# A change to a kernel

A Trainium2 kernel in Tile. Each change is traced through the code before it is run; then its result is given, and at the end why.

## The inputs

From the reference program:

~~~python
D_MODEL = 1024
BATCH = 1
SEQ = 256
DEPTH = 1
DEC_BATCH = 1
DEC_SEQ = 2048
PAST_LEN = 128
GRID_W = 64
WIN_ROWS = 8
WIN_COLS = 16
NA_HEADS = 8
NA_HEAD_DIM = D_MODEL // 16
NA_WIDTH = NA_HEADS * NA_HEAD_DIM
F_GROUPS = 8
F_GROUP_DIM = D_MODEL // 16
F_WIDTH = F_GROUPS * F_GROUP_DIM
MIX_WIDTH = NA_WIDTH + F_WIDTH
IN_WIDTH = 4 * NA_WIDTH + 2 * F_WIDTH
Q_BLOCK_COLS = 16
N_COL_BLOCKS = GRID_W // Q_BLOCK_COLS
K_SLAB_COLS = 2 * Q_BLOCK_COLS
RMS_EPS = 1e-6
NEG_INF = -1e30
kernel_name = 'hybrid_na_fourier_encoder'
_drawn_inputs = setup_inputs
def setup_inputs(seed: int = 0) -> dict:
    key = jax.random.key(seed)
    ks = jax.random.split(key, 12)
    f32 = jnp.float32
    nrm = lambda k, shp: jax.random.normal(k, shp, f32)
    return {
        'x_prompt': nrm(ks[0], (BATCH, SEQ, D_MODEL)),
        'x_sample': nrm(ks[1], (DEC_BATCH, DEC_SEQ, D_MODEL)),
        'w_in': nrm(ks[2], (DEPTH, D_MODEL, IN_WIDTH)) * D_MODEL ** -0.5,
        'rpb': nrm(ks[3], (DEPTH, NA_HEADS, 2 * WIN_ROWS - 1, 2 * WIN_COLS - 1)) * 0.5,
        'w_fourier': nrm(ks[4], (DEPTH, F_WIDTH, F_WIDTH)) * F_WIDTH ** -0.5,
        'b_fourier': nrm(ks[5], (DEPTH, F_WIDTH)) * 0.01,
        'g_pre': 1.0 + 0.1 * nrm(ks[6], (DEPTH, D_MODEL)),
        'g_na': 1.0 + 0.1 * nrm(ks[7], (DEPTH, NA_WIDTH)),
        'g_f': 1.0 + 0.1 * nrm(ks[8], (DEPTH, F_WIDTH)),
        'w_out': nrm(ks[9], (DEPTH, MIX_WIDTH, D_MODEL)) * MIX_WIDTH ** -0.5,
        'g_post': 1.0 + 0.1 * nrm(ks[10], (DEPTH, D_MODEL)),
    }
def setup_inputs(seed=0):
    import zlib
    import numpy as np
    out = dict(_drawn_inputs(seed))
    spreads = {}
    factors = {'b_fourier': 7.811}
    for name, (base, spread) in spreads.items():
        noise = np.random.default_rng([zlib.crc32(name.encode()), seed]).standard_normal(out[name].shape)
        drawn = base * np.exp(spread * noise) if base else spread * noise
        out[name] = __import__('jax').numpy.asarray(drawn.astype(out[name].dtype))
    for name, factor in factors.items():
        out[name] = (out[name] * factor).astype(out[name].dtype)
    return out
~~~

## The kernel

This version passes the check below. Parts that the changes do not touch are left out, as marked.

~~~python
from collections import deque
from contextlib import ExitStack
import numpy as np
import concourse.bacc as bacc
import concourse.bass as bass
import concourse.tile as tile
from concourse import mybir
from concourse.bass_utils import run_bass_kernel_spmd
F32 = mybir.dt.float32
F32R = mybir.dt.float32r
AF = mybir.ActivationFunctionType
ALU = mybir.AluOpType
PSUM = bass.MemoryType.PSUM
DRAM = bass.MemoryType.DRAM
TP, TS = 256, 2048
T = TP + TS
D = 1024
KC = 8
NA = 512
EPS = 1e-6
# ... lines 21 to 26 stand in the diff
YS = 0
FN = 4
YB = 3
# ... lines 30 to 36 stand in the diff
WB = 2
EB = 3
MEND = 59
SQ = 288
MJ = 0
SJ = 1
LASTN = 3
TD = 6
MAN = {mybir.EngineType.Activation, mybir.EngineType.DVE, mybir.EngineType.Pool, mybir.EngineType.SP}
def constants():
    c = {}
    c["ident"] = np.eye(128, dtype=np.float32)
    n1 = np.arange(128)
    f1 = np.zeros((128, 128))
# ... lines 51 to 57 stand in the diff
    for g in range(16):
        for kl in range(4):
            k1 = 4 * g + kl
            for k2 in range(16):
                if k1:
                    k = k1 + 128 * k2
                elif k2 < 8:
                    k = 128 * k2
                else:
                    k = 64 + 128 * (k2 - 8)
                co = np.cos(2 * np.pi * ((n2 * k) % 2048) / 2048) * nrm
                si = np.sin(2 * np.pi * ((n2 * k) % 2048) / 2048) * nrm
                ca = k2 * 4 + kl
                cb = 64 + ca
                r0 = (kl * 2) * 16 + n2
                r1 = (kl * 2 + 1) * 16 + n2
                if k1:
                    d[r0, g, ca] = co
                    d[r1, g, ca] = -si
# ... lines 77 to 84 left out
    dn[:16, 0] = ((-1.0) ** n2) * nrm
    c["dnyq"] = dn
# ... lines 87 to 89 left out
    f256 = np.concatenate([np.cos(ang), np.sin(ang)], axis=1) / np.sqrt(256 * 64)
    c["f256"] = f256.reshape(4, 2, 32, 258).transpose(0, 2, 1, 3).reshape(128, 2, 258)
    f = np.arange(64)
    sl = np.arange(32)
    cs = np.zeros((128, 2, 64))
    c32 = np.zeros((128, 4, 96))
    for b in range(2):
        rows, cols = slice(64 * b, 64 * b + 64), slice(32 * b, 32 * b + 32)
        ang = 2 * np.pi * ((f[:, None] * sl[None, :]) % 64) / 64
        cs[rows, 0, cols] = np.cos(ang)
        cs[rows, 1, cols] = np.where(sl == 0, 0.0, np.sin(ang))
        for x in range(4):
            for r in range(3):
                c32[rows, x, 32 * r + 4 * (2 * x + b)] = (-1.0) ** f
    c["cs"] = cs
    c["c32"] = c32
    cm = np.zeros((128, 2, 40))
    for p in range(128):
        cc = 31 - p % 32
        for b in range(2):
            qc = 32 * b + cc
            ws = min(max(qc - 8, 0), 48)
            kc = 24 * b + np.arange(40)
            cm[p, b] = np.where((kc >= ws) & (kc < ws + 16), 0.0, BIG)
    c["cmask"] = cm.reshape(128, 80)
    rm = np.zeros((128, 11))
    for p in range(128):
        rr = p // 32
        i = np.arange(11)
        rm[p] = np.where((i - rr >= 0) & (i - rr < 8), 0.0, BIG)
    c["rmask"] = rm
    return {k: np.ascontiguousarray(v.astype(np.float32)) for k, v in c.items()}
def layout(inp):
# ... lines 123 to 129 stand in the diff
    a["wz"] = np.stack([m[:, :, h * 128:(h + 1) * 128].transpose(1, 0, 2) for m in (zf, za, k, q) for h in range(4)])
    rpb = inp["rpb"][0]
    rp = np.zeros((4, 8, 12, 79), rpb.dtype)
    for rr in range(4):
        rp[rr, :, :, 24:55] = rpb[:, 3 - rr:15 - rr, :]
    cols = np.arange(32)[:, None] + np.arange(40)[None, :]
    tt = np.stack([rp[:, :, :, cols + s] for s in (8, 0)])
    a["tt"] = tt.reshape(2, 4, 4, 2, 12, 32, 40).transpose(2, 1, 5, 0, 3, 4, 6).reshape(4, 128, 2, 2, 480)
    a["wf"] = inp["w_fourier"][0].reshape(4, 128, 512).transpose(1, 0, 2)
    a["bf"] = inp["b_fourier"][0].reshape(4, 128).T
    a["gpre"] = inp["g_pre"][0].reshape(KC, 128).T
    a["gmix"] = np.concatenate([inp["g_na"][0], inp["g_f"][0]]).reshape(8, 128).T
    a["wo"] = inp["w_out"][0].reshape(2, 4, 128, D)
    a["gpost"] = inp["g_post"][0].reshape(1, D)
    return {k: np.ascontiguousarray(v) for k, v in a.items()}
def pbc(ap, n=128):
    return bass.AP(tensor=ap.tensor, offset=ap.offset, ap=[[0, n]] + [list(d) for d in ap.ap[1:]])
def newton(nc, y, s, t):
    if y.shape[-1] == 1:
        nc.vector.scalar_tensor_tensor(out=t, in0=y, scalar=s, in1=y, op0=ALU.mult, op1=ALU.mult)
    else:
# ... lines 151 to 165 stand in the diff
    nc.tensor.matmul(out, ll, rh, start=False, stop=last)
def build(tc, A, O):
    nc = tc.nc
    es = ExitStack()
    es.enter_context(tc.manual_schedule(engines={mybir.EngineType.PE}))
    cst = es.enter_context(tc.tile_pool(name="cst", bufs=1))
    dr = es.enter_context(tc.tile_pool(name="dr", bufs=1, space=DRAM))
    qD = dr.tile([4, 128, T], F32, name="qD")
    kD = dr.tile([4, 128, T], F32, name="kD")
    vD = dr.tile([2, 36, 32, 512], F32, name="vD")
# ... lines 176 to 183 stand in the diff
    ident = cst.tile([128, 128], F32, name="ident")
    ones = cst.tile([128, 1], F32, name="ones")
    nc.vector.memset(ones, 1.0)
# ... lines 187 to 197 stand in the diff
    cm = cst.tile([128, 2, 40], F32, name="cm")
    rmask = cst.tile([128, 11], F32, name="rmask")
    pf = ExitStack()
    gp = es.enter_context(tc.tile_pool(name="gp", bufs=NG))
    ph = ExitStack()
    hp = ph.enter_context(tc.tile_pool(name="hp", bufs=1))
    st = ph.enter_context(tc.tile_pool(name="st", bufs=2))
    ps = es.enter_context(tc.tile_pool(name="ps", bufs=3, space=PSUM))
    mmc = [0]
    def mmt(n):
# ... lines 208 to 350 stand in the diff
        mm3(nc, pz, f1h, f1l, uh, ul, True, True)
# ... lines 352 to 363 stand in the diff
            o = st.tile([128, 512], F32, tag="f", name="uo", bufs=3)
# ... lines 365 to 444 stand in the diff
        r = []
        for j in range(2):
            z = gt([128, 2, 512], F32, "zg")
            for i in range(2):
                g8 = (gq * 4 + 2 * j + i) * 8
                nc.sync.dma_start(z[:, i, :], ZD[g8:g8 + 8].rearrange("o n c -> (o n) c"))
            r += [z[:, 0, :], z[:, 1, :]]
        return r
    def load_d(j):
        return load([128, 8, 128], A["d2"][:, 8 * j:8 * j + 8, :], "d2")
    zgs = [load_z(0)]
    d2 = [load_d(0)]
    zgs.append(load_z(1))
    d2.append(load_d(1))
    ph.close()
    kp = es.enter_context(tc.tile_pool(name="kp", bufs=2, side="right"))
    tp = es.enter_context(tc.tile_pool(name="tp", bufs=1, side="right"))
    jl = es.enter_context(tc.tile_pool(name="jl", bufs=3, side="right"))
    pq_ = ExitStack()
    sqp = pq_.enter_context(tc.tile_pool(name="sqp", bufs=1, side="right"))
    sqs = sqp.tile([128, T], F32, name="sqs")
    ab = pf.enter_context(tc.tile_pool(name="ab", bufs=1))
    ptb = [ps.tile([128, 512], F32, tag="t", name="ptb", bufs=2) for i in range(2)]
    for x in ptb:
        nc.vector.memset(x, 0.0)
    pg = ExitStack()
    sm = pg.enter_context(tc.tile_pool(name="smF", bufs=1))
    f256 = sm.tile([128, 2, 258], F32, name="f256")
    nc.sync.dma_start(f256, A["f256"])
# ... lines 474 to 476 left out
    nc.sync.dma_start(cs2, A["cs"])
    c32 = sm.tile([128, 4, 96], F32, name="c32")
    nc.sync.dma_start(c32, A["c32"])
    wf = sm.tile([128, 4, 512], F32, name="wf")
    nc.sync.dma_start(wf, A["wf"])
    AB = []
    for m in range(2):
        AB.append([ab.tile([128, 2, NCOL], F32R, name=f"ab{x}{m}") for x in "hl"])
    a32 = ab.tile([96, NCOL], F32R, name="a32")
    AC = [[x[:, c % 2] for x in AB[c // 2]] for c in range(4)]
    def split_ps(dh, dl, src):
        nc.scalar.copy(dh, src)
        nc.vector.tensor_tensor(out=dl, in0=src, in1=dh.bitcast(F32), op=ALU.subtract)
    def dft(p, c, pairs):
        sts = [(p[32 * r:32 * r + 32], slice(256, 512, 8)) for r in range(3)] if c == 4 else \
            [(p, slice(c * 128, c * 128 + 128))]
        for out, cols in sts:
            for x, (z, d) in enumerate(pairs):
                nc.tensor.matmul(out, z[:, cols], d, start=x == 0, stop=x == len(pairs) - 1)
    def split_ab(c, view, p):
        if c < 4:
            split_ps(view(AC[c][0]), view(AC[c][1]), p)
        else:
            nc.scalar.copy(view(a32), p)
            lo = view(a32[64:96])
            nc.vector.tensor_tensor(out=lo, in0=p[64:96], in1=lo.bitcast(F32), op=ALU.subtract)
    def stage2(gq, zg, c):
# ... lines 504 to 506 left out
        p = ps.tile([np_, 4, 64], F32, tag="c" if x else "b", name="pab", bufs=1 if x else 2)
# ... lines 508 to 511 left out
        if gq == 0:
            p = ps.tile([np_, 1], F32, tag="a", name="pny")
            dft(p, c, [(zg[0], dnyq[:, m:m + 1])])
            split_ab(c, lambda a: a[:, 1024:1025], p)
        if gq == 2:
            p = ps.tile([np_, 129], F32, tag="a", name="pup")
# ... lines 518 to 521 left out
    def pq(m):
        h = gt([128, 2, 512], F32R, "pqh")
        l = gt([128, 2, 512], F32R, "pql")
        for c in range(2):
            p = ps.tile([128, 512], F32, tag="a", name="ppq")
# ... lines 527 to 529 left out
        PQ.append((h, l))
    def pq32():
        p = ps.tile([96, 512], F32, tag="a", name="ppq")
        for c in range(4):
            nc.tensor.matmul(p, c32[:, c], wf[:, c], start=c == 0, stop=c == 3)
        nc.scalar.copy(w32, p)
        nc.vector.tensor_tensor(out=w32[32:64], in0=p[32:64], in1=w32[32:64].bitcast(F32), op=ALU.subtract)
    for gq in range(4):
        for c in range(5):
            stage2(gq, zgs[gq], c)
        if gq < 2:
            zgs.append(load_z(gq + 2))
# ... lines 542 to 545 left out
    pg.close()
    KQ = T // 4
    def load_k(pr):
        kh = kp.tile([128, T], F32R, tag="kh", name="kh")
        kl = kp.tile([128, T], F32R, tag="kl", name="kl")
        return kh, kl
    def fetch_k(kk, pr, x):
        ts = slice(x * (T // 2), (x + 1) * (T // 2))
        nc.sync.dma_start(kk[1][:, ts].bitcast(F32), kD[pr, :, ts])
    def split_k(kk, x):
        ts = slice(x * KQ, (x + 1) * KQ)
        nc.scalar.copy(kk[0][:, ts], kk[1][:, ts].bitcast(F32))
        nc.gpsimd.tensor_tensor(out=kk[1][:, ts], in0=kk[1][:, ts].bitcast(F32), in1=kk[0][:, ts].bitcast(F32),
                                op=ALU.subtract)
    def load_t(pr):
        tt = tp.tile([128, 2, 2, 480], F32, tag="tt", name="tt")
        return tt, [(tt, A["tt"][pr])]
    def mask_t(tt, b, h):
        v = tt[:, b, h].rearrange("p (i x) -> p i x", x=40)
        nc.gpsimd.tensor_tensor(out=v, in0=cm[:, b].unsqueeze(1).to_broadcast([128, 12, 40]), in1=v,
                                op=ALU.subtract)
    def mask_i(ti, tt, b, h):
        nc.gpsimd.tensor_tensor(out=ti[:, b, h].rearrange("p (i x) -> p i x", x=40),
                                in0=tt[:, b, h, :440].rearrange("p (i x) -> p i x", x=40),
                                in1=rmask.unsqueeze(2).to_broadcast([128, 11, 40]), op=ALU.add)
    vmain = {}
    def get_v(pr, key):
        if (pr, key) not in vmain:
            t = jl.tile([128, 2, 128], F32, tag="vm", name="vm", bufs=6)
            blk = key % 9
            nc.sync.dma_start(t, vD[:, 4 * blk:4 * blk + 4, :, pr * 128:pr * 128 + 128]
                              .rearrange("b r c e -> (r c) b e"))
            vmain[pr, key] = t
        return vmain[pr, key]
    def units_of(pr):
        units = []
        for rb in ORDER:
            if rb == 0:
                g = dict(k0=0, nr=4, t0=4, blks=[0])
            elif rb == 1:
                g = dict(k0=4, nr=8, t0=4, blks=[1, 2])
            elif rb == 8:
                g = dict(k0=28, nr=8, t0=0, blks=[7 + 9, 8 + 9])
            else:
                g = dict(k0=4 * rb - 4, nr=11, t0=0, blks=[rb - 1, rb, rb + 1])
            g["rb"] = rb
            g["pr"] = pr
            for b in range(2):
                units.append((g, b))
        return units
    def prep(g):
        rb, pr = g["rb"], g["pr"]
        cs = slice(pr * 128, pr * 128 + 128)
        ts = slice(rb * 256, rb * 256 + 256)
        qh = jl.tile([128, 256], F32R, tag="qh", name="qh", bufs=3)
        ql = jl.tile([128, 256], F32R, tag="ql", name="ql", bufs=3)
        nc.sync.dma_start(ql.bitcast(F32), qD[pr, :, ts])
        g["qh"], g["ql"] = qh, ql
        g["v"] = [get_v(pr, x) for x in g["blks"]]
        ve = jl.tile([88, 2, 128], F32, tag="ve", name="ve", bufs=3)
        for b in range(2):
            c0 = 0 if b == 0 else 24
            nc.sync.dma_start(ve[:8 * g["nr"], b, :], vD[1 - b, g["k0"]:g["k0"] + g["nr"], c0:c0 + 8, cs])
        g["ve"] = ve
        za = jl.tile([128, 256], F32, tag="za", name="za", bufs=3)
        nc.sync.dma_start(za, zD[1, cs, ts])
        g["za"] = za
    def split_q(g):
        qh, ql = g["qh"], g["ql"]
        nc.scalar.copy(qh, ql.bitcast(F32))
        nc.gpsimd.tensor_tensor(out=ql, in0=ql.bitcast(F32), in1=qh.bitcast(F32), op=ALU.subtract)
    U = [units_of(pr) for pr in range(4)]
# ... lines 618 to 632 left out
    wo1 = [[gt([128, 2, 512], F32R, "wo1") for c in range(4)] for n in range(2)]
    for n in range(2):
        for c in range(4):
            nc.sync.dma_start(wo1[n][c].bitcast(F32),
                              woD[1, :, c, :, n * 512:n * 512 + 512].rearrange("x p d -> p x d"))
    prep(U[0][4][0])
    split_q(U[0][0][0])
    pg = ExitStack()
    sm = pg.enter_context(tc.tile_pool(name="smY", bufs=2))
    sqy = pq_.enter_context(tc.tile_pool(name="sqy", bufs=1, side="right"))
    y0 = sqy.tile([128, 2, 4, 128], F32, name="y0")
    fn = []
    for e in range(4):
        Y = sqy.tile([128, T], F32, tag="Y", name="Y", bufs=2)
        for ti in (2, 0, 1):
            n = 386 if ti == 2 else 384
            cs = slice(384 * ti, 384 * ti + n)
            p1 = ps.tile([128, 512], F32, tag="a", name="py1")
            p2 = ps.tile([128, 512], F32, tag="b", name="py2", bufs=2)
            es_ = slice(e * 128, e * 128 + 128)
            for m, p in ((0, p1), (1, p2)):
                if m == 0:
                    nc.tensor.matmul(p[:, :n], w32[:, es_], a32[:, cs], start=True, stop=False)
                for c in range(2):
                    mm3(nc, p[:, :n], PQ[m][0][:, c, es_], PQ[m][1][:, c, es_],
                        AB[m][0][:, c, cs], AB[m][1][:, c, cs], m == 1 and c == 0, c == 1)
            t1 = sm.tile([128, 386], F32, tag="t1", name="t1", bufs=3)
            nc.scalar.activation(t1[:, :n], p1[:, :n], AF.Identity, bias=bfs[:, e:e + 1])
            def comb(out, sl, op, view=None):
                a, b = t1[:, sl], p2[:, sl]
                if view is not None:
                    a, b = view(a), view(b)
                nc.vector.tensor_tensor(out=out, in0=a, in1=b, op=op)
# ... lines 666 to 669 left out
            Y3 = Y[:, TP:].rearrange("p (k l) -> p k l", l=128)
            comb(Y3[:, k20:k20 + nk, l0:64], slice(0, nk * 64), ALU.subtract, lambda a: v3(a)[:, :, l0:64])
            kend = 15 - k20 - nk
            comb(Y3[:, 15 - k20:kend if kend >= 0 else None:-1, 127:64:-1], slice(0, nk * 64), ALU.add,
                 lambda a: v3(a)[:, :, 1:64])
            Yt = Y[:, TP:].rearrange("p (k l) -> p k l", l=64)
            col = lambda a: a.rearrange("p (k l) -> p k l", l=64)[:, :, 0:1]
            if ti == 0:
                comb(Yt[:, 30:20:-2, 0:1], slice(64, 384), ALU.add, col)
            elif ti == 1:
                comb(Yt[:, 12:16:2, 0:1], slice(0, 128), ALU.subtract, col)
                comb(Yt[:, 20:16:-2, 0:1], slice(0, 128), ALU.add, col)
                comb(Yt[:, 1:9:2, 0:1], slice(128, 384), ALU.subtract, col)
                comb(Yt[:, 31:23:-2, 0:1], slice(128, 384), ALU.add, col)
            else:
                comb(Yt[:, 9:17:2, 0:1], slice(0, 256), ALU.subtract, col)
                comb(Yt[:, 23:15:-2, 0:1], slice(0, 256), ALU.add, col)
                comb(Y[:, TP + 1024:TP + 1025], slice(256, 257), ALU.subtract)
                comb(Y[:, 0:129], slice(257, 386), ALU.subtract)
                comb(Y[:, 255:128:-1], slice(258, 385), ALU.add)
                nc.sync.dma_start(yD[1, e, :, :TP], Y[:, :TP])
            if e == 3 and ti == 2:
                sq = sm.tile([128, SQ], F32, tag="sqf", name="sqf", bufs=2)
                nc.scalar.activation(sq[:, :TP], Y[:, :TP], AF.Square)
                nc.vector.tensor_tensor(out=sqs[:, :TP], in0=sqs[:, :TP], in1=sq[:, :TP], op=ALU.add)
                nc.gpsimd.tensor_tensor(out=y0[:, 0, 3], in0=Y[:, :128], in1=y0[:, 1, 3], op=ALU.mult)
            if e == 2 and ti == 2:
                nc.sync.dma_start(y0[:, 0, :3], yD[1, :3, :, :128].rearrange("c p t -> p c t"))
                nc.sync.dma_start(y0[:, 1], zD[0, :, :128].rearrange("(c p) t -> p c t", p=128))
# ... lines 699 to 707 left out
        for i in range(T // SQ):
            ts = slice(i * SQ, i * SQ + SQ)
            if e == 0:
                nc.scalar.activation(sqs[:, ts], Y[:, ts], AF.Square)
            elif e < 3:
                sq = sm.tile([128, SQ], F32, tag="sqf", name="sqf", bufs=2)
# ... lines 714 to 719 left out
    order.enter_context(tc.manual_schedule(engines=MAN))
    pt = ExitStack()
    jp = pt.enter_context(tc.tile_pool(name="jp", bufs=2))
    sm = pt.enter_context(tc.tile_pool(name="smA", bufs=2))
# ... lines 724 to 727 left out
    def f_norm(j):
        if j == 0:
            fn.append(ps.tile([128, 18], F32, tag="a", name="pfn", bufs=3))
# ... lines 731 to 734 left out
    tiles = [{"t": t, "half": 1} for t in range(18)]
# ... lines 736 to 740 left out
    def ys_load(d):
        t, half = d["t"], d["half"]
        ts = slice(t * 128, t * 128 + 128)
# ... lines 744 to 747 left out
        d["raw"] = sm.tile([128, 4, 128], F32, tag="yr", name="yr")
# ... lines 749 to 754 left out
            nc.gpsimd.tensor_tensor(out=d["raw"], in0=d["raw"], in1=d["z"], op=ALU.mult)
# ... lines 756 to 761 left out
        nc.vector.tensor_tensor(out=l[:, :n], in0=d["raw"][:, :n], in1=h[:, :n].bitcast(F32), op=ALU.subtract)
        if "last" in d:
            ys_last(d)
    def ys_last(d):
        h, l, src = d["h"], d["l"], d["last"]
# ... lines 767 to 797 left out
    def a_evac(d, n, p):
# ... lines 799 to 802 left out
        of, xt, sa = d["of"], d["xt"], d["sa"]
# ... lines 804 to 817 left out
    def last_piece(d):
        t = d["t"]
        tr = slice(t * 128, t * 128 + 128)
        of, xt, sa = d["of"], d["xt"], d["sa"]
# ... lines 822 to 843 left out
        nc.scalar.activation(y, l, AF.Exp, scale=-0.5)
# ... lines 845 to 850 left out
    def a_out(d, x):
        t = d["t"]
        tr = slice(t * 128, t * 128 + 128)
        of, xt, sa = d["of"], d["xt"], d["sa"]
# ... lines 855 to 863 left out
    man = [False]
# ... lines 865 to 899 left out
    def fill(k):
        while k > 0:
            if not cur:
# ... lines 903 to 923 left out
                cur.append([d, n, 0, ps.tile([128, 512], F32, tag="a" if x else "b", name="po", bufs=3 if x else 2)])
            d, n, j, p = cur[0]
            half, t = d["half"], d["t"]
# ... lines 927 to 957 left out
    def scores(u):
# ... lines 959 to 961 left out
        kk = [k.rearrange("p (r c) -> p r c", c=64) for k in KK[u["pr"]]]
# ... lines 963 to 972 left out
        for h in range(2):
# ... lines 974 to 977 left out
            nc.scalar.activation(w[:, h, :n], w[:, h, :n], AF.Exp, bias=m[:, h:h + 1], scale=-1.0,
                                 accum_out=m[:, 2 + h:3 + h])
# ... lines 980 to 1015 left out
    def pv(u):
        g, b, pr = u["g"], u["b"], u["pr"]
# ... lines 1018 to 1026 left out
        ts = slice(rb * 256, rb * 256 + 256)
# ... lines 1028 to 1035 left out
        else:
            sq = jp.tile([128, 4, 32], F32, tag="sqa", name="sqa", bufs=2)
# ... lines 1038 to 1050 left out
    NU = len(UU) // 4
    WO = []
    KK = {0: knext}
    TT, TI = {0: ttn}, {0: tin}
    sq3 = sqy.tile([128, T], F32, tag="Y", name="sq3", bufs=2)
    for s in range(len(UU) + LAG + 2):
        pr, i = divmod(s, NU)
# ... lines 1058 to 1096 left out
        if pr == 0 and FN - 4 <= i < FN - 1:
            ts = slice(TP + (i + 4 - FN) * 683, min(TP + (i + 5 - FN) * 683, T))
            nc.scalar.activation(sq3[:, ts], Y[:, ts], AF.Square)
        if pr == 0 and FN - 3 <= i < FN:
            ts = slice(TP + (i + 3 - FN) * 683, min(TP + (i + 4 - FN) * 683, T))
# ... lines 1102 to 1122 left out
        if 0 < pr < 4 and i in (1, 2, 3, 4):
            if i == 1:
                TI[pr] = tp.tile([128, 2, 2, 440], F32, tag="ti", name="ti")
# ... lines 1126 to 1130 left out
    order.enter_context(tc.manual_schedule(engines=MAN))
    man[0] = True
# ... lines 1133 to 1138 left out
def kernel(**inputs):
    arrays = {**layout({k: np.asarray(v) for k, v in inputs.items()}), **constants()}
    nc = bacc.Bacc("TRN2", target_bir_lowering=False, num_devices=1, dynamic_dma_scratch_size=1024)
    A = {k: nc.dram_tensor(k, v.shape, mybir.dt.from_np(v.dtype), kind="ExternalInput").ap()
# ... lines 1143 to 1149 left out
~~~

## The check

Each version is built for the chip and then run in the instruction-level simulator with its race detector on. The run must end, and the outputs must be finite and agree with the reference within bounds. A version can fail by a data race, a semaphore race, a deadlock, NaN or inf, wrong values, a read of memory that it has not written, or a refusal by the build. The simulator fills memory that was never written with NaN and refuses most reads of bytes that still belong to an earlier tile. Tile gives a tile its slot at its first write; tiles of one tag take their slots in the order in which the code first writes them, while other ready work may be reordered; a deadlock over slots is found when the kernel is built.

## Change 1, to the kernel above

~~~diff
--- before.py
+++ after.py
@@ -21,6 +21,7 @@
 BIG = 1e30
 NCOL = 1154
 NG = 13
+NK = 21
 ORDER = [0, 1, 8, 2, 3, 4, 5, 6, 7]
 LAG = 2
 FS = 2
@@ -30,7 +31,7 @@
 FR = 8
 FR0 = 7
 AS = 8
-XP = range(3, 14, 2)
+XP = range(5, 16, 2)
 AR = 24
 WS0 = 1
 PB = 2
@@ -51,7 +52,7 @@
     for k1 in range(64):
         f1[:, 2 * k1] = np.cos(2 * np.pi * ((k1 * n1) % 128) / 128)
         f1[:, 2 * k1 + 1] = np.sin(2 * np.pi * ((k1 * n1) % 128) / 128) if k1 else (-1.0) ** n1
-    c["f1"] = f1.reshape(8, 4, 2, 2, 128).transpose(0, 2, 1, 3, 4).reshape(128, 128)
+    c["f1"] = f1.reshape(8, 4, 2, 2, 128).transpose(2, 0, 1, 3, 4).reshape(128, 128)
     nrm = 1.0 / np.sqrt(2048 * 64)
     n2 = np.arange(16)
     d = np.zeros((128, 16, 128))
@@ -123,7 +124,9 @@
     a = {}
     x = np.concatenate([inp["x_prompt"].reshape(TP, D), inp["x_sample"].reshape(TS, D)], 0)
     a["xn"] = x
-    a["xt"] = x.reshape(9, 4, 2, 32, KC, 128).transpose(0, 2, 5, 4, 1, 3).reshape(18, 128, KC, 128)
+    a["xt"] = x[:TP].reshape(4, 2, 32, KC, 128).transpose(1, 4, 3, 0, 2).reshape(2, 128, KC, 128)
+    a["xs"] = x[TP:].reshape(8, 4, 2, 2, 16, KC, 128).transpose(4, 6, 5, 2, 0, 1, 3).reshape(16, 128, KC, 128)
+    a["xq"] = x.reshape(3, 3, 4, 2, 32, 2, 4, 128).transpose(0, 5, 3, 7, 6, 1, 2, 4).reshape(3, 2, 2, 128, 4, 384)
     w = inp["w_in"][0].reshape(KC, 128, 6, 512)
     q, k, v, za, u, zf = [w[:, :, i] for i in range(6)]
     a["wv"], a["wu"] = [m.reshape(4, 2, 128, 512).transpose(0, 2, 1, 3) for m in (v, u)]
@@ -151,15 +154,6 @@
         nc.vector.tensor_tensor(out=t, in0=y, in1=y, op=ALU.mult)
         nc.vector.tensor_tensor(out=t, in0=t, in1=s, op=ALU.mult)
     nc.vector.tensor_scalar(t, t, -0.5, 1.5, ALU.mult, ALU.add)
-def rsqrt_act(nc, pool, dst, ssum, n, scale):
-    s = pool.tile([128, n], F32, tag="rs", name="rs")
-    nc.vector.tensor_scalar(s, ssum, scale, EPS, ALU.mult, ALU.add)
-    y = pool.tile([128, n], F32, tag="ry", name="ry")
-    nc.scalar.activation(y, s, AF.Sqrt)
-    nc.vector.reciprocal(y, y)
-    t = pool.tile([128, n], F32, tag="rt", name="rt")
-    newton(nc, y, s, t)
-    nc.vector.tensor_tensor(out=dst, in0=y, in1=t, op=ALU.mult)
 def mm3(nc, out, lh, ll, rh, rl, first, last):
     nc.tensor.matmul(out, lh, rh, start=first, stop=False)
     nc.tensor.matmul(out, lh, rl, start=False, stop=False)
@@ -176,8 +170,6 @@
     zD = dr.tile([2, 512, T], F32, name="zD")
     ZD = dr.tile([128, 16, 512], F32, name="ZD")
     uD = dr.tile([TP, 512], F32, name="uD")
-    invD = dr.tile([1, T], F32, name="invD")
-    sD = dr.tile([1, T], F32, name="sD")
     oD = dr.tile([T, D], F32, name="oD")
     yD = dr.tile([2, 4, 128, T], F32, name="yD")
     woD = dr.tile([2, 2, 4, 128, D], F32, name="woD")
@@ -187,11 +179,9 @@
     epst = cst.tile([128, 1], F32, name="epst")
     nc.vector.memset(epst, EPS)
     gpre = cst.tile([128, KC], F32, name="gpre")
-    gpq = cst.tile([128, KC], F32, name="gpq")
     gmix = cst.tile([128, KC], F32, name="gmix")
     bfs = cst.tile([128, 4], F32, name="bfs")
     invt = cst.tile([128, 18], F32, name="invt")
-    invu = cst.tile([128, 16], F32, name="invu")
     invf = cst.tile([128, 18], F32, name="invf")
     inva = cst.tile([128, 18], F32, name="inva")
     dnyq = cst.tile([128, 2], F32, name="dnyq")
@@ -208,143 +198,89 @@
         x = mmc[0] % 5 > 2
         mmc[0] += 1
         return ps.tile([128, n], F32, tag="t" if x else "a", name="mm", bufs=2 if x else 3)
-    hH = hp.tile([128, KC, T], F32R, name="hH")
-    hL = hp.tile([128, KC, T], F32R, name="hL")
-    raw = hp.tile([128, 2, 2, 512], F32, tag="ib", name="raw")
+    inv_all = hp.tile([128, T], F32, name="inv_all")
+    onesq = hp.tile([128, 128], F32, name="onesq")
+    nc.gpsimd.memset(onesq, 1.0)
     def gt(shape, dtype, name):
         return gp.tile(shape, dtype, tag="g", name=name)
     def load(shape, src, name):
         t = gt(shape, F32, name)
         nc.sync.dma_start(t, src)
         return t
-    def split(raw, shape, g, eng):
-        eng.tensor_tensor(out=raw, in0=raw, in1=g.unsqueeze(2).to_broadcast(shape), op=ALU.mult)
-        wh = gt(shape, F32R, "wh")
-        nc.scalar.copy(wh, raw)
-        wl = gt(shape, F32R, "wl")
-        nc.vector.tensor_tensor(out=wl, in0=raw, in1=wh.bitcast(F32), op=ALU.subtract)
-        return wh, wl
     US = [128, 2, 512]
-    def load_w(name, kp):
-        nc.sync.dma_start(raw[:, kp % 2], A[name][kp])
-    def w_tiles():
-        return gt(US, F32R, "wh"), gt(US, F32R, "wl")
-    def fold_u(kp):
+    BS = [128, KC, 128]
+    W = {"v": [], "u": []}
+    wt = []
+    wn = [0]
+    def chunk():
+        if wn[0] % 3 == 0:
+            wt.append(hp.tile([128, 3, 512], F32R, tag="k6", name="wc", bufs=NK))
+        wn[0] += 1
+        return wt[-1][:, (wn[0] - 1) % 3]
+    def split_w(m, src, ks=range(2)):
+        for k in ks:
+            h, l = chunk(), chunk()
+            g = gpre[:, len(W[m]):len(W[m]) + 1]
+            nc.scalar.activation(h, src[:, k], AF.Copy, scale=g)
+            nc.vector.scalar_tensor_tensor(out=l, in0=src[:, k], scalar=g, in1=h.bitcast(F32),
+                                           op0=ALU.mult, op1=ALU.subtract)
+            W[m].append((h, l))
+    def fold_u(raw):
         t = gt(US, F32, "uc")
-        gj = raw[:, kp % 2].rearrange("p k (g j) -> p k g j", j=64)
+        gj = raw.rearrange("p k (g j) -> p k g j", j=64)
         hgs = t.rearrange("p k (h g s) -> p k h g s", h=2, s=32)
         for k in range(2):
             nc.scalar.copy(hgs[:, k, :, :, 0], gj[:, k, :, ::32].rearrange("p g h -> p h g"))
         for h, op in ((0, ALU.add), (1, ALU.subtract)):
             nc.gpsimd.tensor_tensor(out=hgs[:, :, h, :, 1:], in0=gj[:, :, :, 1:32], in1=gj[:, :, :, 63:32:-1], op=op)
         return t
-    def split_w(w, kp, ks=range(2), src=None):
-        wh, wl = w
-        for k in ks:
-            g = gpre[:, 2 * kp + k:2 * kp + k + 1]
-            r = (raw[:, kp % 2] if src is None else src)[:, k]
-            nc.scalar.activation(wh[:, k], r, AF.Copy, scale=g)
-            nc.vector.scalar_tensor_tensor(out=wl[:, k], in0=r, scalar=g, in1=wh[:, k].bitcast(F32),
-                                           op0=ALU.mult, op1=ALU.subtract)
     def xload(c):
-        return load([128, KC, 128], A["xt"][c], "xr")
-    man = ExitStack()
-    man.enter_context(tc.manual_schedule(engines=MAN))
-    warm = cst.tile([128, 1], F32, name="warm")
-    nc.scalar.activation(warm, ones, AF.Sqrt)
-    nc.sync.dma_start(raw[:, 0, 0], A["wv"][0][:, 0])
-    nc.sync.dma_start(gpre, A["gpre"])
-    xs = [gt([128, KC, 128], F32, "xr")]
-    nc.sync.dma_start(xs[0][:, :4], A["xt"][0][:, :4])
-    nc.sync.dma_start(raw[:, 0, 1], A["wv"][0][:, 1])
-    nc.sync.dma_start(xs[0][:, 4:], A["xt"][0][:, 4:])
-    load_w("wv", 1)
-    xs.append(xload(1))
-    wv = [w_tiles() for j in range(4)]
+        xs[c] = load(BS, A["xt"][c] if c < 2 else A["xs"][c - 2], "xr")
     def x_split(c, ks=slice(0, 8)):
-        xr = xs[c][:, ks]
-        ts = slice(c * 128, c * 128 + 128)
-        h, l = hH[:, ks, ts], hL[:, ks, ts]
-        nc.scalar.copy(h, xr)
-        (nc.gpsimd if c in XP else nc.vector).tensor_tensor(out=l, in0=xr, in1=h.bitcast(F32), op=ALU.subtract)
+        if c not in xh:
+            xh[c] = gt(BS, F32R, "xh"), gt(BS, F32R, "xl")
+        h, l = xh[c][0][:, ks], xh[c][1][:, ks]
+        nc.scalar.copy(h, xs[c][:, ks])
+        (nc.gpsimd if c in XP else nc.vector).tensor_tensor(out=l, in0=xs[c][:, ks], in1=h.bitcast(F32),
+                                                            op=ALU.subtract)
     def x_square(c):
-        xr = xs[c]
+        xr = xs.pop(c)
         nc.scalar.activation(xr, xr, AF.Square)
-        sq = st.tile([128, 128], F32, tag="sq", name="sq", bufs=4)
-        nc.vector.tensor_reduce(out=sq, in_=xr.rearrange("p k t -> p t k"), axis=mybir.AxisListType.X, op=ALU.add)
-        return sq
-    def v_mm(c, kps):
-        if c not in vps:
-            vps[c] = ps.tile([128, 512], F32, tag="b", name="pv", bufs=2) if c % 7 > 4 else mmt(512)
-        ts = slice(c * 128, c * 128 + 128)
-        for kp in kps:
-            for k in range(2):
-                kk = 2 * kp + k
-                mm3(nc, vps[c], hH[:, kk, ts], hL[:, kk, ts], wv[kp][0][:, k], wv[kp][1][:, k],
-                    kk == 0, kk == KC - 1)
+        if c % 2 == 0:
+            sqs_[c] = st.tile([128, 256], F32, tag="sq", name="sq")
+        nc.vector.tensor_reduce(out=sqs_[c - c % 2][:, c % 2 * 128:c % 2 * 128 + 128],
+                                in_=xr.rearrange("p k t -> p t k"), axis=mybir.AxisListType.X, op=ALU.add)
+    def stats(c):
+        p = ps.tile([128, 256], F32, tag="c", name="pst", bufs=1)
+        nc.tensor.matmul(p, onesq, sqs_.pop(c), start=True, stop=True)
+        s, y, t = [st.tile([128, 256], F32, tag="r" + x, name="r" + x, bufs=1) for x in "syt"]
+        nc.vector.tensor_scalar(s, p, 1.0 / D, EPS, ALU.mult, ALU.add)
+        nc.scalar.activation(y, s, AF.Sqrt)
+        nc.vector.reciprocal(y, y)
+        newton(nc, y, s, t)
+        nc.vector.tensor_tensor(out=y, in0=y, in1=t, op=ALU.mult)
+        for x in range(2):
+            yx = y[:, 128 * x:128 * x + 128]
+            nc.vector.tensor_tensor_reduce(out=t[:, 128 * x:128 * x + 128], in0=yx, in1=ident, scale=1.0, scalar=0.0,
+                                           op0=ALU.mult, op1=ALU.add, accum_out=invt[:, c + x:c + x + 1])
+            if c:
+                nc.scalar.copy(inv_all[:, TP:].rearrange("p (a b x n) -> p n b a x", b=2, x=8, n=16)[:, c + x - 2],
+                               yx.rearrange("p (b a x) -> p b a x", b=2, x=8))
+        if c == 0:
+            nc.scalar.copy(inv_all[:, :TP], y)
+    def p_mm(m, c, kps):
+        if (m, c) not in acc:
+            acc[m, c] = mmt(512)
+        xh_, xl_ = xh[c]
+        for kk in range(2 * kps[0], 2 * kps[-1] + 2):
+            mm3(nc, acc[m, c], xh_[:, kk], xl_[:, kk], W[m][kk][0], W[m][kk][1], kk == 0, kk == KC - 1)
     def v_out(c):
         o = st.tile([128, 512], F32, tag="f", name="vo", bufs=3)
-        nc.scalar.activation(o, vps.pop(c), AF.Copy, scale=invt[:, c:c + 1])
-        nc.sync.dma_start(vD[c % 2, c // 2 * 4:c // 2 * 4 + 4].rearrange("r c e -> (r c) e"), o)
-    def stats(c):
-        p = ps.tile([128, 2], F32, tag="c", name="pst", bufs=1)
-        for j in range(2):
-            nc.tensor.matmul(p[:, j:j + 1], sqs_.pop(c + j), ones, start=True, stop=True)
-        rsqrt_act(nc, st, invt[:, c:c + 2], p, 2, 1.0 / D)
-    f1 = st.tile([128, 128], F32, name="f1", bufs=1)
-    f1h = st.tile([128, 128], F32R, name="f1h", bufs=1)
-    f1l = st.tile([128, 128], F32R, name="f1l", bufs=1)
-    sqs_, vps = {}, {}
-    uw, uc = [], []
-    split_w(wv[0], 0, (0,))
-    x_split(0, slice(0, 4))
-    split_w(wv[0], 0, (1,))
-    x_split(0, slice(4, 8))
-    load_w("wv", 2)
-    xs.append(xload(2))
-    split_w(wv[1], 1)
-    x_split(1)
-    load_w("wv", 3)
-    xs.append(xload(3))
-    split_w(wv[2], 2)
-    x_split(2)
-    split_w(wv[3], 3)
-    for c, kps in ((0, (0, 1)), (1, (0, 1)), (0, (2,)), (1, (2,)), (2, (0, 1, 2)), (0, (3,)), (1, (3,)), (2, (3,))):
-        v_mm(c, kps)
-    sqs_[0] = x_square(0)
-    for c in range(18):
-        if c + 3 < 18:
-            x_split(c + 3)
-        if c + 1 < 18:
-            sqs_[c + 1] = x_square(c + 1)
-        if c + 4 < 18:
-            xs.append(xload(c + 4))
-        if c > 2:
-            v_mm(c, range(4))
-        if c % 2 == 1:
-            stats(c - 1)
-        if c % 2 == 0 and c > 1:
-            v_out(c - 2)
-            v_out(c - 1)
-        if c == 5:
-            for t, n in ((ident, "ident"), (gmix, "gmix"), (bfs, "bf"), (dnyq, "dnyq"), (rmask, "rmask"), (f1, "f1")):
-                nc.sync.dma_start(t, A[n])
-            nc.sync.dma_start(cm, A["cmask"].rearrange("p (b x) -> p b x", b=2))
-        if c == 7:
-            nc.vector.tensor_scalar(gpq, gpre, -0.125, None, ALU.mult)
-            nc.scalar.copy(f1h, f1)
-            nc.vector.tensor_tensor(out=f1l, in0=f1, in1=f1h.bitcast(F32), op=ALU.subtract)
-        if c in (11, 12):
-            load_w("wu", c - 11)
-        if c in (14, 16):
-            uc.append(fold_u(c // 2 - 7))
-            load_w("wu", c // 2 - 5)
-        if c in (15, 17):
-            uw.append(w_tiles())
-            split_w(uw[-1], c // 2 - 7, src=uc[-1])
-    v_out(16)
-    v_out(17)
-    man.close()
+        nc.scalar.activation(o, acc.pop(("v", c)), AF.Copy, scale=invt[:, c:c + 1])
+        if c < 2:
+            nc.sync.dma_start(vD[c, :4].rearrange("r c e -> (r c) e"), o)
+        else:
+            nc.sync.dma_start(vD[:, 4:].rearrange("b r (h n) e -> n b (r h) e", n=16)[c - 2], o)
     pend = []
     def u_stage1(n2, uh, ul):
         pz = ps.tile([128, 512], F32, tag="b", name="pz", bufs=2)
@@ -352,12 +288,8 @@
         z = st.tile([128, 512], F32, tag="f", name="z", bufs=3)
         nc.vector.tensor_copy(z, pz)
         nc.sync.dma_start(ZD[:, n2, :], z)
-    def u_mm(g, p, ks):
-        cols = slice(g * 128, g * 128 + 128) if g < 2 else slice(TP + g - 2, T, 16)
-        for k in ks:
-            wh, wl = uw[k // 2]
-            mm3(nc, p, hH[:, k, cols], hL[:, k, cols], wh[:, k % 2, :], wl[:, k % 2, :], k == 0, k == KC - 1)
-    def u_out(g, p):
+    def u_out(g):
+        p = acc.pop(("u", g))
         if pend:
             u_stage1(*pend.pop())
         if g < 2:
@@ -365,80 +297,274 @@
             nc.scalar.activation(o, p, AF.Copy, scale=invt[:, g:g + 1])
             nc.sync.dma_start(uD[g * 128:g * 128 + 128, :], o)
             return
-        n2 = g - 2
-        uh = st.tile([128, 512], F32R, tag="fh", name="uh", bufs=2)
-        nc.scalar.activation(uh, p, AF.Copy, scale=invu[:, n2:n2 + 1])
-        ul = st.tile([128, 512], F32R, tag="ul", name="ul", bufs=1)
-        nc.vector.scalar_tensor_tensor(out=ul, in0=p, scalar=invu[:, n2:n2 + 1], in1=uh.bitcast(F32),
+        uh = st.tile([128, 512], F32R, tag="e", name="uh", bufs=6)
+        nc.scalar.activation(uh, p, AF.Copy, scale=invt[:, g:g + 1])
+        ul = st.tile([128, 512], F32R, tag="e", name="ul", bufs=6)
+        nc.vector.scalar_tensor_tensor(out=ul, in0=p, scalar=invt[:, g:g + 1], in1=uh.bitcast(F32),
                                        op0=ALU.mult, op1=ALU.subtract)
-        pend.append((n2, uh, ul))
-    BS = [128, KC, 128]
-    uw += [w_tiles() for x in range(2)]
-    for gs in (range(4), *((g,) for g in range(4, 14)), range(14, 18)):
-        ps_ = [mmt(512) for g in gs]
-        for g, p in zip(gs, ps_):
-            u_mm(g, p, range(4))
-        if gs[0] == 0:
-            p18 = ps.tile([18, 128], F32, tag="c", name="p18", bufs=1)
-            nc.tensor.transpose(p18, invt, ident)
-            t18 = st.tile([18, 128], F32, name="t18", bufs=1)
-            nc.vector.tensor_copy(t18, p18)
-            nc.sync.dma_start(invD.rearrange("o (t p) -> (o t) p", p=128), t18)
-            nc.sync.dma_start(invu, invD[0:1, TP:].rearrange("o (p n) -> p (o n)", n=16))
-            for x in (2, 3):
-                split_w(uw[x], x, src=fold_u(x))
-            inv_bc = hp.tile([128, T], F32, tag="ib", name="inv_bc")
-            nc.sync.dma_start(inv_bc, pbc(invD[0:1, :]))
-        if gs[0] == 14:
-            nraw = load(BS, A["wz"][0], "wr")
-            nw = split(nraw, BS, gpre, nc.gpsimd)
-        for g, p in zip(gs, ps_):
-            u_mm(g, p, range(4, 8))
-            u_out(g, p)
-    CH = [slice(0, 256)] + [slice(TP + 512 * i, TP + 512 * i + 512) for i in range(4)]
-    for b in range(16):
-        kind, blk = divmod(b, 4)
-        wh, wl = nw
-        if b < 15:
-            nw = split(load(BS, A["wz"][b + 1], "wr"), BS, gpq if b + 1 >= 12 else gpre, nc.gpsimd)
-        hf, c = divmod(b // 2, 4)
-        if b % 2 == 0:
-            wraw = load([128, D], A["wo"][hf, c], "wr")
+        pend.append((g - 2, uh, ul))
+    NX = ((0, 0), (0, 1), (1, 0), (1, 1))
+    bop = {}
+    nx = {}
+    def n_load(sg):
+        for kh, b in NX:
+            nx[kh, b] = hp.tile([128, 4, 384], F32, tag="k6", name="nx", bufs=NK)
+            nc.sync.dma_start(nx[kh, b], A["xq"][sg, kh, b])
+    def n_scale(sg, kh, b, k):
+        v = nx[kh, b][:, k].rearrange("p (a j) -> p a j", a=3)
+        iv = inv_all[:, 768 * sg:768 * sg + 768].rearrange("p (a b j) -> p b a j", a=3, b=2)[:, b]
+        g = gpre[:, 4 * kh + k:4 * kh + k + 1]
+        nc.vector.scalar_tensor_tensor(out=v, in0=v, scalar=g, in1=iv, op0=ALU.mult, op1=ALU.mult)
+    def n_diff(x):
+        T2 = lambda o, i, j, op: nc.gpsimd.tensor_tensor(out=o, in0=i, in1=j, op=op)
+        if x == 0:
+            nx["t3"] = hp.tile([128, 4, 384], F32, tag="k6", name="nt", bufs=NK)
+            T2(nx["t3"], nx[1, 1], nx[0, 1], ALU.subtract)
+            T2(nx[0, 1], nx[0, 1], nx[0, 0], ALU.subtract)
+        elif x == 1:
+            T2(nx[0, 0], nx["t3"], nx[0, 0], ALU.add)
         else:
-            g = gmix[:, hf * 4 + c:hf * 4 + c + 1]
-            oh = gt([128, D], F32R, "wh")
-            nc.scalar.activation(oh, wraw, AF.Copy, scale=g)
-            ol = gt([128, D], F32R, "wl")
-            nc.vector.scalar_tensor_tensor(out=ol, in0=wraw, scalar=g, in1=oh.bitcast(F32), op0=ALU.mult,
-                                           op1=ALU.subtract)
-            nc.sync.dma_start(woD[hf, 0, c], oh.bitcast(F32))
-            nc.sync.dma_start(woD[hf, 1, c], ol.bitcast(F32))
-        rows = slice(blk * 128, blk * 128 + 128)
-        for cs in CH:
-            n = cs.stop - cs.start
-            p = mmt(512)
-            for k in range(KC):
-                mm3(nc, p[:, :n], wh[:, k, :], wl[:, k, :], hH[:, k, cs], hL[:, k, cs], k == 0, k == KC - 1)
-            if pend:
+            T2(nx[1, 0], nx[0, 0], nx[1, 0], ALU.subtract)
+    BSRC = ((0, 0), (1, 0), (0, 0), "t3", (0, 1), (1, 1), (1, 0))
+    def b_split(j):
+        h, l = [hp.tile([128, 4, 384], F32R, tag="k6", name="x" + x, bufs=NK) for x in "hl"]
+        src = nx[BSRC[j]]
+        nc.scalar.copy(h, src)
+        nc.vector.tensor_tensor(out=l, in0=src, in1=h.bitcast(F32), op=ALU.subtract)
+        bnew[j] = h, l
+        if j in (0, 1):
+            n_diff(j + 1)
+    ASRC = ((0, 0), (0, 1), 1, (1, 0), 0, (0, 1), (1, 1))
+    def w_load(i):
+        wr[i] = [load(BS, A["wz"][2 * (i % 8) + x], "wr") for x in range(2)]
+    def w_sums(i, last=False):
+        h = lambda f, k: wr[i][f][:, 4 * k:4 * k + 4]
+        T2 = lambda o, i, j, op: nc.gpsimd.tensor_tensor(out=o, in0=i, in1=j, op=op)
+        if last:
+            T2(h(0, 1), h(0, 1), wo[i][:, 1], ALU.subtract)
+            return
+        wo[i] = gt([128, 2, 4, 128], F32, "ws")
+        T2(wo[i][:, 0], h(1, 0), h(1, 1), ALU.add)
+        T2(wo[i][:, 1], wo[i][:, 0], h(0, 0), ALU.subtract)
+        T2(h(1, 0), h(0, 0), h(1, 0), ALU.subtract)
+    def a_split(i, j):
+        x = ASRC[j]
+        o = gt([128, 2, 4, 128], F32R, "wa")
+        src = wr[i][x[0]][:, 4 * x[1]:4 * x[1] + 4] if type(x) is tuple else wo[i][:, x]
+        if i % 8 < 6:
+            nc.scalar.copy(o[:, 0], src)
+            nc.vector.tensor_tensor(out=o[:, 1], in0=src, in1=o[:, 0].bitcast(F32), op=ALU.subtract)
+        else:
+            nc.scalar.activation(o[:, 0], src, AF.Copy, scale=-0.125)
+            nc.vector.scalar_tensor_tensor(out=o[:, 1], in0=src, scalar=-0.125, in1=o[:, 0].bitcast(F32),
+                                           op0=ALU.mult, op1=ALU.subtract)
+        aop[i, j] = o
+        if j == 1:
+            w_sums(i, True)
+    bnew, aop, wr, wo = {}, {}, {}, {}
+    man = ExitStack()
+    man.enter_context(tc.manual_schedule(engines=MAN))
+    warm = cst.tile([128, 1], F32, name="warm")
+    nc.scalar.activation(warm, ones, AF.Sqrt)
+    f1 = st.tile([128, 128], F32, name="f1", bufs=1)
+    f1h = st.tile([128, 128], F32R, name="f1h", bufs=1)
+    f1l = st.tile([128, 128], F32R, name="f1l", bufs=1)
+    sqs_, acc, xs, xh = {}, {}, {}, {}
+    raw = {0: gt(US, F32, "wr")}
+    nc.sync.dma_start(raw[0][:, 0], A["wv"][0][:, 0])
+    nc.sync.dma_start(gpre, A["gpre"])
+    xs[0] = gt(BS, F32, "xr")
+    nc.sync.dma_start(xs[0][:, :4], A["xt"][0][:, :4])
+    nc.sync.dma_start(raw[0][:, 1], A["wv"][0][:, 1])
+    nc.sync.dma_start(xs[0][:, 4:], A["xt"][0][:, 4:])
+    raw[1] = load(US, A["wv"][1], "wr")
+    xload(1)
+    split_w("v", raw[0][:, 0:1], (0,))
+    x_split(0, slice(0, 4))
+    split_w("v", raw[0][:, 1:2], (0,))
+    x_split(0, slice(4, 8))
+    raw[2] = load(US, A["wv"][2], "wr")
+    xload(2)
+    split_w("v", raw[1])
+    x_split(1)
+    raw[3] = load(US, A["wv"][3], "wr")
+    xload(3)
+    split_w("v", raw[2])
+    x_split(2)
+    nc.sync.dma_start(ident, A["ident"])
+    split_w("v", raw[3])
+    for c in range(2):
+        x_square(c)
+    for x in range(2):
+        raw[4 + x] = load(US, A["wu"][x], "wr")
+    x_split(3)
+    for c, kps in ((0, (0, 1)), (1, (0, 1)), (0, (2,)), (1, (2,)), (2, (0, 1, 2)), (0, (3,)), (1, (3,)), (2, (3,)),
+                   (3, range(4))):
+        p_mm("v", c, kps)
+    for c in range(2, 4):
+        x_square(c)
+    raw[6] = load(US, A["wu"][2], "wr")
+    nc.sync.dma_start(f1, A["f1"])
+    split_w("u", fold_u(raw[4]))
+    raw[7] = load(US, A["wu"][3], "wr")
+    stats(0)
+    split_w("u", fold_u(raw[5]))
+    for c in range(2):
+        v_out(c)
+    xload(4)
+    split_w("u", fold_u(raw[6]))
+    stats(2)
+    split_w("u", fold_u(raw[7]))
+    for c in range(2, 4):
+        v_out(c)
+    nc.scalar.copy(f1h, f1)
+    nc.vector.tensor_tensor(out=f1l, in0=f1, in1=f1h.bitcast(F32), op=ALU.subtract)
+    x_split(4)
+    x_square(4)
+    for c in range(5, 8):
+        xload(c)
+    for kps in (0, 1), (2,), (3,):
+        for c in range(4):
+            p_mm("u", c, kps)
+    x_split(5)
+    x_square(5)
+    for c in range(4):
+        u_out(c)
+    for c in range(4, 18):
+        if c < 15:
+            x_split(c + 2)
+            x_square(c + 2)
+        if c == 14:
+            x_split(17)
+            x_square(17)
+        if c + 4 < 18:
+            xload(c + 4)
+        p_mm("v", c, range(4))
+        if c % 2 == 0 and c < 14:
+            stats(c)
+        if c in (14, 15):
+            if c == 14:
+                stats(14)
+            else:
+                stats(16)
+        v_out(c)
+        if c == 5:
+            for t, n in ((gmix, "gmix"), (bfs, "bf"), (dnyq, "dnyq"), (rmask, "rmask")):
+                nc.sync.dma_start(t, A[n])
+            nc.sync.dma_start(cm, A["cmask"].rearrange("p (b x) -> p b x", b=2))
+        if c == 12:
+            n_load(0)
+        if c == 13:
+            w_load(0)
+        if c == 15:
+            w_sums(0)
+            w_load(1)
+        if c in (15, 16):
+            for kh, b in NX[2 * (c - 15):2 * (c - 15) + 2]:
+                for k in range(4):
+                    n_scale(0, kh, b, k)
+        if c == 16:
+            n_diff(0)
+            for j in range(3):
+                a_split(0, j)
+            b_split(0)
+        if c == 17:
+            for j in range(3, 7):
+                a_split(0, j)
+            b_split(1)
+        p_mm("u", c, range(4))
+        u_out(c)
+    for j in range(2, 7):
+        b_split(j)
+    man.close()
+    for i in range(24):
+        sg, pr = divmod(i, 8)
+        kind, blk = divmod(2 * pr, 4)
+        if pr == 0:
+            bop = dict(bnew)
+        o = [st.tile([128, 768], F32, tag="f", name="f", bufs=3) for x in range(2)]
+        uu = {}
+        def e_(name):
+            uu[name] = st.tile([128, 384], F32, tag="e", name=name, bufs=6)
+            return uu[name]
+        def dst(f, b):
+            if kind % 2 == 0:
+                return o[f].rearrange("p (x b c) -> p b x c", b=2, c=32)[:, b]
+            if kind == 1:
+                return o[f].rearrange("p (a b j) -> p b a j", b=2, j=128)[:, b]
+            return o[f].rearrange("p (a b r c) -> p b a r c", b=2, r=4, c=32)[:, b, :, :, ::-1]
+        def src(a):
+            if kind % 2 == 0:
+                return a.rearrange("p (x c) -> p x c", c=32)
+            if kind == 1:
+                return a.rearrange("p (a j) -> p a j", j=128)
+            return a.rearrange("p (a r c) -> p a r c", r=4, c=32)
+        def comb(f, b, u, p, op=ALU.add):
+            nc.vector.tensor_tensor(out=dst(f, b), in0=src(uu[u]), in1=src(p), op=op)
+        def store(f):
+            if kind < 2:
+                global_silu[0] = nc.scalar.activation(o[f], o[f], AF.Silu)
+                nc.sync.dma_start(zD[kind, (blk + f) * 128:(blk + f) * 128 + 128, 768 * sg:768 * sg + 768], o[f])
+            else:
+                nc.sync.dma_start((kD if kind == 2 else qD)[blk + f, :, 768 * sg:768 * sg + 768], o[f])
+        global_silu = [None]
+        for j in range(7):
+            if i < 23:
+                if j == 0:
+                    w_sums(i + 1)
+                a_split(i + 1, j)
+            if j == 3 and i < 22:
+                w_load(i + 2)
+            if sg < 2:
+                if pr == 3 and j == 4:
+                    n_load(sg + 1)
+                x = 7 * (pr - 4) + j
+                if 0 <= x < 16:
+                    n_scale(sg + 1, *NX[x // 4], x % 4)
+                if x == 16:
+                    n_diff(0)
+                if x == 19:
+                    b_split(0)
+                if pr == 7 and j:
+                    b_split(j)
+            if j == 5 and i < 16:
+                hf, c = divmod(i // 2, 4)
+                if i % 2 == 0:
+                    wraw = load([128, D], A["wo"][hf, c], "wr")
+                else:
+                    g = gmix[:, hf * 4 + c:hf * 4 + c + 1]
+                    oh = gt([128, D], F32R, "wh")
+                    nc.scalar.activation(oh, wraw, AF.Copy, scale=g)
+                    ol = gt([128, D], F32R, "wl")
+                    nc.vector.scalar_tensor_tensor(out=ol, in0=wraw, scalar=g, in1=oh.bitcast(F32), op0=ALU.mult,
+                                                   op1=ALU.subtract)
+                    nc.sync.dma_start(woD[hf, 0, c], oh.bitcast(F32))
+                    nc.sync.dma_start(woD[hf, 1, c], ol.bitcast(F32))
+            p = mmt(512)[:, :384]
+            at = aop.pop((i, j))
+            bh, bl = bop[j]
+            for k in range(4):
+                mm3(nc, p, at[:, 0, k], at[:, 1, k], bh[:, k], bl[:, k], k == 0, k == 3)
+            if j == 1 and pend:
                 u_stage1(*pend.pop())
-            f = st.tile([128, 512], F32, tag="f", name="f", bufs=3)
-            if kind == 1:
-                nc.vector.tensor_tensor(out=f[:, :n], in0=p[:, :n], in1=inv_bc[:, cs], op=ALU.mult)
-            elif kind == 3:
-                c3 = lambda a: a.rearrange("p (x c) -> p x c", c=32)
-                nc.vector.tensor_tensor(out=c3(f[:, :n])[:, :, ::-1], in0=c3(p[:, :n]), in1=c3(inv_bc[:, cs]),
-                                        op=ALU.mult)
+            if j == 0:
+                nc.scalar.copy(e_("s1"), p)
+            elif j == 1:
+                comb(0, 0, "s1", p)
+            elif j < 4:
+                u = uu["s1" if j == 2 else "u2"]
+                nc.vector.tensor_tensor(out=e_("u%d" % j), in0=u, in1=p, op=ALU.add)
+            elif j == 4:
+                nc.vector.tensor_tensor(out=e_("u4"), in0=uu["u2"], in1=p, op=ALU.add)
+                comb(1, 1, "u3", p)
+            elif j == 5:
+                comb(0, 1, "u4", p)
+                store(0)
             else:
-                for i in range(2):
-                    half = lambda a: a.rearrange("p (a b r c) -> p a b r c", b=2, r=4, c=32)[:, :, i]
-                    nc.vector.tensor_tensor(
-                        out=f[:, :n].rearrange("p (a r b c) -> p a r b c", r=4, b=2, c=32)[:, :, :, i],
-                        in0=half(p[:, :n]), in1=half(inv_bc[:, cs]), op=ALU.mult)
-            if kind < 2:
-                silu = nc.scalar.activation(f[:, :n], f[:, :n], AF.Silu)
-                nc.sync.dma_start(zD[kind, rows, cs], f[:, :n])
-            else:
-                nc.sync.dma_start((kD if kind == 2 else qD)[blk, :, cs], f[:, :n])
+                comb(1, 0, "u3", p, ALU.subtract)
+                store(1)
+        if kind < 2:
+            silu = global_silu[0]
     with tc.issue_after(silu.ins):
         nc.scalar.preload_act_table_set("natural_log_exp_and_others")
     def load_z(gq):
~~~

### Trace

1. Hunks in order. `NK = 21` sizes a new tag `k6`; `XP` moves odd splits. The `f1` row order, `xt` (prompt only), `xs` (16 chunks) and `xq` (3 x 2 x 2 blocks) change on the host. `rsqrt_act`, `invD`, `sD`, `gpq` and `invu` go. `hH`/`hL`/`raw` are replaced by `inv_all`, `onesq`, `k6` tiles and per-chunk `xh` tiles in tag `g` (13 slots). Stats become a [128,256] matmul in PSUM tag `c`. v and u run per chunk. The 16 projection blocks become 24 iterations of a seven-product block scheme, with tags `e` (6) and `f` (3).

2. Do the sample chunks have the order that v, u and f1 expect? `reshape(8,4,2,2,16,...)` makes token = 256a+64r+32b+16h+n. The transpose gives chunk n with column 64b+8a+2r+h. The f1 row index is token//16 = 16a+4r+2b+h, and `transpose(2,0,1,3,4)` reorders it to (b,a,r,h). The matmul over partitions therefore pairs like with like, and `pend.append((g - 2, ...))` gives n2 = n.

3. v store: `"b r (h n) e -> n b (r h) e"` at c-2, over rows 4 to 35. Partition 64b+2(4a+r)+h goes to vD[b, 4+4a+r, 16h+n], which is correct. The destination view is [2,64,512] while `o` is [128,512]. The b step (36*32*512) cannot be merged with 64 steps of 16*512. The element counts are equal and the flattened order agrees. The Trainium skill does not say whether the builder accepts a copy with unequal ranks. This remains a build risk.

4. `inv_all`: the view `(a b x n)` puts the chunk column at 256a+128b+16x+n, with x=2r+h, thus 32r+16h+n inside a block. `xq` has token axes (a,r,c) under index b, and `iv` reads `(a b j)` with j=32r+c. These agree. The prompt part has chunk b, column 32r+c, and is copied straight. They agree too.

5. Stats: `onesq` as stationary replicates the column sum over all partitions. The second Newton branch runs since the width is 256. `tensor_tensor_reduce` with `ident` extracts the diagonal into `invt[:, c+x]`; ident's DMA is issued before stats(0). The input y stays intact because out goes to t. At c=4, x_square(4) and (5) have run. At c=14 chunks 16 and 17 are both squared, and at c=15 stats(16) precedes the first `n_scale`, which needs all sixteen chunks. No read comes before its write.

6. Does the scheme give the right products? w_sums: ws0 = A21+A22, ws1 = ws0-A11, h(1,0) = A11-A21; after j=1, h(0,1) = A12-ws1. ASRC yields A11, A12, S2, S3, S1, S4, A22. For B: t3 = B22-B12 is taken before nx[0,1] = B12-B11; after split 0, nx[0,0] = t3+B11 = T2; after split 1, nx[1,0] = T2-B21 = T4. BSRC yields B11, B21, T2, T3, T1, B22, T4.

7. Combination: C11=P0+P1; u2=P0+P2; u3=u2+P3; u4=u2+P4; C22=u3+P4; C12=u4+P5; C21=u3-P6. Each equals the Winograd identity. `store(0)` follows C12 and `store(1)` follows C21, so both halves of each `o` are written.

8. Layouts of the outputs: kinds 0 and 2 write `(x b c)`, the natural order. Kind 1 writes `(a b j)`, as the old block order. Kind 3 writes `(a b r c)` reversed in c, as before; its scale -0.125 applies when i%8 is 6 or 7. The destination there has three free dims, and the passing `fold_u` ran with three unmergeable ones as well. A VectorE read of one PSUM operand is legal. gpre enters through `n_scale` and once only.

9. Is `k6` short? Weights take 32 chunks in 11 tiles. n_load adds 4 at c=12, t3 makes 16, b_split(0) and (1) make 20. b_split(2) comes after all PE work of c=17, which frees the weights. In steady state: 14 operands, nx 4 at pr=3, t3 19, b_split(0) at pr=6 j=5 makes 21 exactly. At pr=7 j=1 two slots are needed, and bop[0] was last read at j=0 of pr=7. This repeats for each j. `bop = dict(bnew)` keeps old operands apart. It closes.

10. Tag `g`, 13 slots. Start: after x_split(2) 11 are live. After xload(7): xh0 to 3 (8), xh4 (2), xs5 to 7 = 13. x_split(5) waits for u matmuls of chunk 0, which do not need x_split(5). c=16: xh16/17 4, wr0 2, ws 1, wr1 2, three a = 12. c=17 peaks at 12.

11. Iteration i=1, j=3: a 8, ws 1, wr2 2, wraw 1 = 12, so the second load of `w_load(3)` waits for matmul (1,3). Its operand already exists, so PE frees it. a_split(2,4) waits for matmul (1,4), likewise ready. At j=5, `ol` may wait for matmul (1,5), whose a tile was made one iteration earlier. PSUM evacuations before it need `e` slots, 4 per iteration of 6, and `f` slots, 2 per iteration of 3. No cycle is found.

12. PSUM tags remain a 3, t 2, b 2, c 1 = 8 banks. v 0 to 3 and u 0 to 3 use separate slots, and each v_out is written before the u matmul that reuses its slot. In the changed projection part every accumulation group has its own bank, first matmul with start.

13. Space: hp is 21*6144+9216+512 = 138752, against 156672 before. st is about 28 KiB against about 16 KiB. The sum shrinks.

14. Other names: `silu` is the last store of kind 1, defined at the end. Whether `rsqrt_act` or `invD` is used in left-out lines cannot be seen. The `tensor_tensor_reduce` in `stats` is new; its operands are all SBUF fp32 in one quadrant. z, uh and ul fit their tags.

15. Weighing: index maps, products, slot counts and orders close. The riskiest access is the `vD` store in step 3 with unequal rank; its element order agrees. After it comes the `k6` peak of exactly 21, closed by `if pr == 7 and j:`. The forecast is a pass, with a build refusal as the main alternative.

Verdict before the run: it passes the check (chance of passing: 77 in 100).

### Result

The version passed the check.

## Why change 1 passed

A near version deadlocked:

~~~text
DeadlockException: Deadlock detected!
Tile xl_168 (needed by I-170, InstTensorTensor from kernel.py::244) is waiting for a slot of tag 'g' of pool 'gp' (bufs=13); all of that tag's slots are held by wr_157, wr_159, xh_121, xh_139, xh_152, xh_167, xl_122, xl_140, xl_153, xr_110, xr_116, xr_132, xr_145.
If the tiles on a line above must be live at the same time, raise bufs= for their tag or give some of them another tag.
  line 1273, in kernel: with tile.TileContext(nc) as tc:
~~~

From that version to this one (the hunks that bear on the fault; 2 others are left out):

~~~diff
--- before.py
+++ after.py
@@ -395,12 +393,14 @@
     x_split(2)
     nc.sync.dma_start(ident, A["ident"])
+    split_w("v", raw[3])
+    for c in range(2):
+        x_square(c)
     for x in range(2):
         raw[4 + x] = load(US, A["wu"][x], "wr")
-    split_w("v", raw[3])
     x_split(3)
     for c, kps in ((0, (0, 1)), (1, (0, 1)), (0, (2,)), (1, (2,)), (2, (0, 1, 2)), (0, (3,)), (1, (3,)), (2, (3,)),
                    (3, range(4))):
         p_mm("v", c, kps)
-    for c in range(2):
+    for c in range(2, 4):
         x_square(c)
     raw[6] = load(US, A["wu"][2], "wr")
@@ -412,6 +412,4 @@
     for c in range(2):
         v_out(c)
-    for c in range(2, 4):
-        x_square(c)
     xload(4)
     split_w("u", fold_u(raw[6]))
~~~

The place that decides is tag `g` (13 slots) at start-up. Each `xr` tile lives until `x_square`, which comes later in the written order that `manual_schedule` keeps, and each `xh`/`xl` pair lives until its u matmuls. At `x_split(3)` this version has already run `split_w("v", raw[3])` and `x_square(0)`, `x_square(1)`. Live are `xr` 2 and 3, `raw[4]`, `raw[5]` and eight split tiles: 12.

The near version squared chunks 0 and 1 only after the matmuls. Its demand was 4 `xr`, 2 `wr` and 8 split tiles, 14 for 13 slots. The message lists exactly that: `wr_157`, `wr_159`, four `xr`, four `xh`, three `xl`, with `xl_168` waiting. The `xr` tiles wait for their squares, the `wr` tiles for their `fold_u` calls and the split tiles for their u matmuls, all written after `x_split(3)`.

Moving `x_square(2)` and `x_square(3)` ahead of `raw[6]` also matters. Without that move, eight split tiles, two `xr`, `raw[4]` to `raw[6]` and the first `uc` would need 14 (not run). Now that point needs 12.

The deciding rule is from the message and the stated Tile behaviour: tiles live together on one tag may not exceed its `bufs`.

On a chip. No chip run of this version is shown, and a pass in the simulator leaves that open.

The trace in hindsight. Step 10 came nearest. Its counts of 11, 13, 12 and 12 recount correctly, but it jumped from `x_split(2)` to `xload(7)`, so the 12 live tiles at `x_split(3)` and at the first `uc`, where the near version's order fails, were never counted. Step 12 is false in "v 0 to 3 and u 0 to 3 use separate slots": `mmt` has five slots, and u 1 to 3 reuse the `a` slots of v 0 to 2, guarded by `v_out`. The result settles step 3's doubt for the builder and simulator: the unequal-rank `vD` store is accepted. Step 14's doubt about left-out uses of `rsqrt_act` and `invD` is settled by the pass as well.

To carry over. When a rewrite puts inputs, splits and raw weights on one tag under a manual schedule, count the live tiles at every start-up allocation, placing each release at the tile's last reader in written order.
